# A change to a kernel

A Trainium2 kernel in Tile for eight cores. Each change is traced through the code before it is run; then its result is given, and at the end why.

## The inputs

From the reference program:

~~~python
D_MODEL = 1024
BATCH = 1
SEQ = 1024
DEPTH = 1
D_MIX = D_MODEL
CONF_WIDTH = D_MIX // 2
CONF_HEADS = 8
SCONV_WIDTH = D_MIX - CONF_WIDTH
SCONV_HEADS = 8
CONF_KERNEL = 31
SCONV_KERNEL = 3
D_IN = 2 * CONF_WIDTH + 3 * SCONV_WIDTH
N_GROUPS = 4
EXPERTS_PER_GROUP = 4
N_EXPERTS = N_GROUPS * EXPERTS_PER_GROUP
TOP_K_IN_GROUP = 2
D_EXPERT = 256
D_PLE = 256
LN_EPS = 1e-5
ALPHA = (2.0 * DEPTH) ** 0.25
BETA = (8.0 * DEPTH) ** -0.25
kernel_name = "hybrid_conformer_shortconv_hiermoe_deepnorm"
_drawn_inputs = setup_float32
def setup_float32(seed: int = 0) -> dict:
    key = jax.random.key(0)
    ks = jax.random.split(key, 32)
    f32 = jnp.float32
    nrm = lambda k, shape, s: jax.random.normal(k, shape, f32) * s
    L = DEPTH
    return {
        "x": nrm(ks[0], (BATCH, SEQ, D_MODEL), 1.0),
        "p": nrm(ks[1], (DEPTH, BATCH, SEQ, D_PLE), 1.0),
        "ln_in_g": 1.0 + nrm(ks[2], (D_MODEL,), 0.02),
        "ln_in_b": nrm(ks[3], (D_MODEL,), 0.02),
        "w_in": nrm(ks[4], (L, D_MODEL, D_IN), D_MODEL ** -0.5),
        "b_in": nrm(ks[5], (L, D_IN), 0.02),
        "conf_dw_w": nrm(ks[6], (L, CONF_KERNEL, CONF_WIDTH), CONF_KERNEL ** -0.5),
        "conf_dw_b": nrm(ks[7], (L, CONF_WIDTH), 0.02),
        "conf_ln_g": 1.0 + nrm(ks[8], (L, CONF_WIDTH), 0.02),
        "conf_ln_b": nrm(ks[9], (L, CONF_WIDTH), 0.02),
        "sc_w": nrm(ks[10], (L, SCONV_KERNEL, SCONV_WIDTH), SCONV_KERNEL ** -0.5),
        "sc_b": nrm(ks[11], (L, SCONV_WIDTH), 0.02),
        "w_out": nrm(ks[12], (L, D_MIX, D_MODEL), BETA * D_MIX ** -0.5),
        "b_out": nrm(ks[13], (L, D_MODEL), 0.02),
        "ln1_g": 1.0 + nrm(ks[14], (L, D_MODEL), 0.02),
        "ln1_b": nrm(ks[15], (L, D_MODEL), 0.02),
        "w_rg": nrm(ks[16], (L, D_MODEL, N_GROUPS), D_MODEL ** -0.5),
        "b_rg": nrm(ks[17], (L, N_GROUPS), 0.01),
        "w_re": nrm(ks[18], (L, D_MODEL, N_EXPERTS), D_MODEL ** -0.5),
        "b_re": nrm(ks[19], (L, N_EXPERTS), 0.01),
        "w_gate": nrm(ks[20], (L, N_EXPERTS, D_MODEL, D_EXPERT), D_MODEL ** -0.5),
        "w_up": nrm(ks[21], (L, N_EXPERTS, D_MODEL, D_EXPERT), D_MODEL ** -0.5),
        "w_down": nrm(ks[22], (L, N_EXPERTS, D_EXPERT, D_MODEL), BETA * D_EXPERT ** -0.5),
        "w_pg": nrm(ks[23], (L, D_MODEL, D_MODEL), D_MODEL ** -0.5),
        "b_pg": nrm(ks[24], (L, D_MODEL), 0.02),
        "w_pp": nrm(ks[25], (L, D_PLE, D_MODEL), BETA * D_PLE ** -0.5),
        "ln2_g": 1.0 + nrm(ks[26], (L, D_MODEL), 0.02),
        "ln2_b": nrm(ks[27], (L, D_MODEL), 0.02),
    }
def setup_float32(seed=0):
    import zlib
    import numpy as np
    out = dict(_drawn_inputs(seed))
    spreads = {}
    factors = {'b_in': 3.606,
     'conf_dw_b': 5.188,
     'conf_ln_g': 17.868,
     'conf_ln_b': 36.539,
     'sc_b': 24.813,
     'b_out': 11.309,
     'b_rg': 24.644,
     'b_re': 26.659,
     'b_pg': 29.752,
     'ln2_g': 22.386,
     'ln2_b': 24.661}
    for name, (base, spread) in spreads.items():
        noise = np.random.default_rng([zlib.crc32(name.encode()), seed]).standard_normal(out[name].shape)
        drawn = base * np.exp(spread * noise) if base else spread * noise
        out[name] = __import__('jax').numpy.asarray(drawn.astype(out[name].dtype))
    for name, factor in factors.items():
        out[name] = (out[name] * factor).astype(out[name].dtype)
    return out
def setup_inputs():
    return {k: jnp.asarray(v).astype(jnp.bfloat16) for k, v in setup_float32(0).items()}
~~~

## The kernel

This version passes the check below. Parts that the changes do not touch are left out, as marked.

~~~python
# ... lines 1 to 6 stand in the diff
ALU = mybir.AluOpType
AX = mybir.AxisListType
ALPHA = 2.0 ** 0.25
EPS = 1e-5
GROUPS = [list(range(8))]
def input_shard_spec():
    quad = ("core_b", "hbm")
    return {
        "conf_dw_w": (None, None, quad),
        "conf_dw_b": (None, quad),
        "sc_w": (None, None, quad),
        "sc_b": (None, quad),
        "w_gate": (None, None, None, "hbm"),
        "w_up": (None, None, None, "hbm"),
        "w_down": (None, None, "hbm", None),
    }
def kernel(tc, ins, outs):
    nc = tc.nc
    out = outs[0]
    pid = nc.partition_id()
    half = pid // 4
# ... lines 28 to 33 stand in the diff
        x_t = [sb1.tile([128, 1024], BF, name=f"x{t}") for t in range(4)]
        x_halo = sb1.tile([32, 1024], BF, name="xhalo")
        x_own = sb1.tile([128, 1024], BF, name="xown")
        lnw = sb.tile([128, 2, 8], BF, name="lnw")
        nc.scalar.dma_start(out=lnw[:, 0, :], in_=ins["ln_in_g"][:].rearrange("(p c) -> p c", p=128))
        nc.scalar.dma_start(out=lnw[:, 1, :], in_=ins["ln_in_b"][:].rearrange("(p c) -> p c", p=128))
        for t in range(4):
            nc.sync.dma_start(out=x_t[t][:], in_=x2[bass.ds(half * 512 + t * 128, 128), :])
        nc.sync.dma_start(out=x_halo[:], in_=x2[bass.ds(half * 480, 32), :])
        dww = sb.tile([34, 128], BF, name="dww")
        nc.scalar.dma_start(out=dww[0:31, :], in_=ins["conf_dw_w"][0])
        nc.scalar.dma_start(out=dww[31:34, :], in_=ins["sc_w"][0])
        w_in = sb1.tile([128, 8, 5, 128], BF, name="w_in")
        win_v = ins["w_in"][0].rearrange("(p c) (k n) -> p c k n", p=128, k=5)
        for k in (1, 0, 3, 4, 2):
            nc.scalar.dma_start(out=w_in[:, :, k, :], in_=win_v[:, :, k, bass.ds(quad * 128, 128)])
        vec = sb.tile([8, 128], BF, name="vec")
        nc.gpsimd.dma_start(out=vec[0:5, :], in_=ins["b_in"][0].rearrange("(k n) -> k n", k=5)[:, bass.ds(quad * 128, 128)])
        nc.gpsimd.dma_start(out=vec[5:6, :], in_=ins["conf_dw_b"][:, :])
        nc.gpsimd.dma_start(out=vec[6:7, :], in_=ins["sc_b"][:, :])
        cvec = sb.tile([8, 128], BF, name="cvec")
        nc.gpsimd.dma_start(out=cvec[0:4, :], in_=ins["conf_ln_g"][0].rearrange("(k n) -> k n", k=4))
        nc.gpsimd.dma_start(out=cvec[4:8, :], in_=ins["conf_ln_b"][0].rearrange("(k n) -> k n", k=4))
        x_own_v = x2.rearrange("(h r i) d -> h r i d", h=2, r=8)
        p_own = sb.tile([128, 256], BF, name="pown")
        p_own_v = ins["p"][0, 0].rearrange("(h r i) d -> h r i d", h=2, r=8)
        for h in range(2):
            nc.sync.dma_start(out=x_own[h * 64:(h + 1) * 64, :], in_=x_own_v[h, bass.ds(pid, 1), :, :].rearrange("a i d -> (a i) d"))
            nc.sync.dma_start(out=p_own[h * 64:(h + 1) * 64, :], in_=p_own_v[h, bass.ds(pid, 1), :, :].rearrange("a i d -> (a i) d"))
        hf_tab = nc.inline_tensor(np.array([[0.0]] * 4 + [[1.0]] * 4, dtype=np.float32), name="hf_tab")
        hflag = sb.tile([128, 1], F32, name="hflag")
        nc.sync.dma_start(out=hflag[:], in_=hf_tab[bass.ds(pid, 1), :].broadcast_to([128, 1]))
        w_out = sb.tile([128, 8, 1024], BF, name="w_out")
        nc.sync.dma_start(out=w_out[:], in_=ins["w_out"][0].rearrange("(c p) d -> p c d", p=128))
        bc = sb.tile([128, 5, 1024], BF, name="bc")
        for i, k in enumerate(["b_out", "ln1_g", "ln1_b", "ln2_g", "ln2_b"]):
            nc.sync.dma_start(out=bc[:, i, :], in_=ins[k][0:1, :].broadcast_to([128, 1024]))
        inb = sb.tile([128, 2, 1024], BF, name="inb")
        nc.sync.dma_start(out=inb[:, 0, :], in_=ins["ln_in_g"][:].unsqueeze(0).broadcast_to([128, 1024]))
        nc.sync.dma_start(out=inb[:, 1, :], in_=ins["ln_in_b"][:].unsqueeze(0).broadcast_to([128, 1024]))
        ln1v = sb.tile([128, 2, 8], BF, name="ln1v")
        nc.sync.dma_start(out=ln1v[:, 0, :], in_=ins["ln1_g"][0].rearrange("(p c) -> p c", p=128))
        nc.sync.dma_start(out=ln1v[:, 1, :], in_=ins["ln1_b"][0].rearrange("(p c) -> p c", p=128))
        w_r = sb.tile([128, 8, 20], BF, name="w_r")
        nc.sync.dma_start(out=w_r[:, :, 0:4], in_=ins["w_rg"][0].rearrange("(p c) n -> p c n", p=128))
        nc.sync.dma_start(out=w_r[:, :, 4:20], in_=ins["w_re"][0].rearrange("(p c) n -> p c n", p=128))
        b_r = sb.tile([128, 20], BF, name="b_r")
        nc.sync.dma_start(out=b_r[:, 0:4], in_=ins["b_rg"][0:1, :].broadcast_to([128, 4]))
        nc.sync.dma_start(out=b_r[:, 4:20], in_=ins["b_re"][0:1, :].broadcast_to([128, 16]))
        wg = sb.tile([128, 4, 8, 128], BF, name="wg")
        wu = sb.tile([128, 4, 8, 128], BF, name="wu")
        wd = sb.tile([128, 4, 1024], BF, name="wd")
        for dst, nm in ((wg, "w_gate"), (wu, "w_up")):
            v = ins[nm][0].rearrange("(g e) (p c) f -> e p g c f", g=4, p=128)
            for g in range(4):
                nc.sync.dma_start(out=dst[:, g], in_=v[bass.ds(exp_i, 1), :, g].rearrange("a p c f -> (a p) c f"))
        vd = ins["w_down"][0].rearrange("(g e) f d -> e f g d", g=4)
        nc.sync.dma_start(out=wd[:], in_=vd[bass.ds(exp_i, 1)].rearrange("a f g d -> (a f) g d"))
        w_pp = sb.tile([128, 2, 1024], BF, name="w_pp")
        nc.sync.dma_start(out=w_pp[:], in_=ins["w_pp"][0].rearrange("(p c) d -> p c d", p=128))
        w_pg = sb.tile([128, 8, 1024], BF, name="w_pg")
        nc.sync.dma_start(out=w_pg[:], in_=ins["w_pg"][0].rearrange("(p c) d -> p c d", p=128))
        b_pg = sb.tile([1, 1024], BF, name="b_pg")
        nc.sync.dma_start(out=b_pg[:], in_=ins["b_pg"][0:1, :])
        idf = sb.tile([128, 128], F32, name="idf")
        nc.vector.memset(idf[:], 0.0)
        nc.gpsimd.affine_select(out=idf[:], in_=idf[:], compare_op=ALU.not_equal, fill=1.0, base=0,
                                pattern=[[-1, 128]], channel_multiplier=1)
        ident = sb.tile([128, 128], BF, name="ident")
        nc.vector.tensor_copy(out=ident[:], in_=idf[:])
        ones_f = sb.tile([128, 128], F32, name="ones_f")
        nc.vector.memset(ones_f[:], 1.0)
        ones_b = sb.tile([128, 128], BF, name="ones_b")
        nc.vector.memset(ones_b[:], 1.0)
        mhalf = sb.tile([128, 1], F32, name="mhalf")
        nc.vector.memset(mhalf[:], -0.5)
        def rstd_of(var, name):
            ve = wk.tile([128, 1], F32, name=name + "_ve", tag="ve", bufs=4)
            n = var.shape[0]
            nc.vector.tensor_scalar(out=ve[0:n], in0=var, scalar1=EPS, scalar2=None, op0=ALU.add)
            rs = wk.tile([128, 1], F32, name=name + "_rs", tag="rs", bufs=4)
            nc.gpsimd.tensor_tensor(out=rs[0:n], in0=ve[0:n], in1=mhalf[0:n], op=ALU.pow)
            return rs
        def ln_rows(src, n, name, out_t):
            st = wk.tile([128, 2, 6], F32, name=name + "_st", tag="st", bufs=4)
            for q in range(2):
                nc.vector.bn_stats(out=st[0:n, q, :], in_=src[0:n, q * 512:(q + 1) * 512])
            mv = wk.tile([128, 2], F32, name=name + "_mv", tag="mv", bufs=4)
            nc.vector.bn_aggr(out=mv[0:n], in_=st[0:n].rearrange("p a b -> p (a b)"))
            rs = rstd_of(mv[0:n, 1:2], name)
            nc.vector.tensor_scalar(out=out_t[0:n], in0=src[0:n], scalar1=mv[0:n, 0:1], scalar2=rs[0:n],
                                    op0=ALU.subtract, op1=ALU.mult)
# ... lines 126 to 129 left out
        cvT = sb.tile([128, 8], F32, name="cvT")
        dwT = sb.tile([128, 34], F32, name="dwT")
        diag = sb1.tile([128, 34, 128], BF, name="diag")
        send = sb.tile([128, 8, 2, 64], BF, name="send")
        a_ext = sb1.tile([128, 544], BF, name="a_ext")
        u_ext = sb1.tile([128, 544], BF, name="u_ext")
        with tc.psum_pool(name="ps1", bufs=1) as ps:
            tw = ps.tile([128, 512], BF, name="tw", tag="tp", bufs=3)
            nc.tensor.transpose(out=tw[:, 0:34], in_=dww[0:34, :], identity=ident[0:34, 0:34])
            nc.vector.tensor_copy(out=dwT[:], in_=tw[:, 0:34])
            tv = ps.tile([128, 512], BF, name="tv", tag="tp", bufs=3)
            nc.tensor.transpose(out=tv[:, 0:7], in_=vec[0:7, :], identity=ident[0:7, 0:7])
            nc.tensor.transpose(out=tv[:, 8:16], in_=cvec[0:8, :], identity=ident[0:8, 0:8])
            nc.vector.tensor_copy(out=vT[:, 0:7], in_=tv[:, 0:7])
            nc.vector.tensor_copy(out=cvT[:], in_=tv[:, 8:16])
            for k in range(34):
                nc.vector.tensor_scalar(out=diag[:, k, :], in0=ident[:], scalar1=dwT[:, k:k + 1], scalar2=None, op0=ALU.mult)
            xh = [sb1.tile([128, 1024], BF, name=f"xh{t}") for t in range(4)]
            xh_h = sb1.tile([32, 1024], BF, name="xh_h")
            for t in range(4):
                ln_rows(x_t[t], 128, f"l{t}", xh[t])
            ln_rows(x_halo, 32, "lh", xh_h)
            for c in range(8):
                tp = ps.tile([128, 512], BF, name=f"tp{c}", tag="tp", bufs=3)
                for t in range(4):
                    nc.tensor.transpose(out=tp[:, t * 128:(t + 1) * 128], in_=xh[t][:, c::8], identity=ident[:])
                if c % 2:
                    nc.vector.tensor_scalar(out=xT[:, c, 32:544], in0=tp[:], scalar1=lng[:, 0, c:c + 1],
                                            scalar2=lng[:, 1, c:c + 1], op0=ALU.mult, op1=ALU.add)
                else:
                    nc.scalar.activation(out=xT[:, c, 32:544], in_=tp[:], func=ACT.Identity,
                                         bias=lng[:, 1, c:c + 1], scale=lng[:, 0, c:c + 1])
            tph = ps.tile([128, 8, 32], BF, name="tph", tag="tp", bufs=3)
            for c in range(8):
                nc.tensor.transpose(out=tph[:, c, :], in_=xh_h[0:32, c::8], identity=ident[0:32, 0:32])
            for c in range(8):
                nc.vector.tensor_scalar(out=xT[:, c, 0:32], in0=tph[:, c, :], scalar1=lng[:, 0, c:c + 1],
                                        scalar2=lng[:, 1, c:c + 1], op0=ALU.mult, op1=ALU.add)
            def proj(k, halo):
                pm = ps.tile([128, 512], F32, name=f"pm{k}", tag="mm", bufs=3)
                ph = ps.tile([128, 512], F32, name=f"ph{k}", tag="mh", bufs=2) if halo else None
                for c in range(8):
                    nc.tensor.matmul(pm[:], w_in[:, c, k, :], xT[:, c, 32:544], start=(c == 0), stop=(c == 7))
                if halo:
                    for c in range(8):
                        nc.tensor.matmul(ph[:, 0:32], w_in[:, c, k, :], xT[:, c, 0:32], start=(c == 0), stop=(c == 7))
                return pm, ph
            sig = sb1.tile([128, 544], BF, name="sig")
            pm, ph = proj(1, True)
            nc.scalar.activation(out=sig[:, 32:544], in_=pm[:], func=ACT.Sigmoid, bias=vT[:, 1:2])
            nc.scalar.activation(out=sig[:, 0:32], in_=ph[:, 0:32], func=ACT.Sigmoid, bias=vT[:, 1:2])
            pm, ph = proj(0, True)
            nc.vector.scalar_tensor_tensor(out=a_ext[:, 32:544], in0=pm[:], scalar=vT[:, 0:1], in1=sig[:, 32:544], op0=ALU.add, op1=ALU.mult)
            nc.vector.scalar_tensor_tensor(out=a_ext[:, 0:32], in0=ph[:, 0:32], scalar=vT[:, 0:1], in1=sig[:, 0:32], op0=ALU.add, op1=ALU.mult)
            nc.vector.tensor_scalar(out=a_ext[:, 0:32], in0=a_ext[:, 0:32], scalar1=hflag[:], scalar2=None, op0=ALU.mult)
            csb = sb1.tile([128, 544], BF, name="csb")
            pm, ph = proj(3, True)
            nc.scalar.activation(out=csb[:, 32:544], in_=pm[:], func=ACT.Identity, bias=vT[:, 3:4])
            nc.scalar.activation(out=csb[:, 0:32], in_=ph[:, 0:32], func=ACT.Identity, bias=vT[:, 3:4])
            pm, ph = proj(4, True)
            nc.vector.scalar_tensor_tensor(out=u_ext[:, 32:544], in0=pm[:], scalar=vT[:, 4:5], in1=csb[:, 32:544], op0=ALU.add, op1=ALU.mult)
            nc.vector.scalar_tensor_tensor(out=u_ext[:, 0:32], in0=ph[:, 0:32], scalar=vT[:, 4:5], in1=csb[:, 0:32], op0=ALU.add, op1=ALU.mult)
            nc.vector.tensor_scalar(out=u_ext[:, 0:32], in0=u_ext[:, 0:32], scalar1=hflag[:], scalar2=None, op0=ALU.mult)
            bsb = sb1.tile([128, 512], F32, name="bsb")
            pm, ph = proj(2, False)
            nc.scalar.activation(out=bsb[:], in_=pm[:], func=ACT.Identity, bias=vT[:, 2:3])
            pc = ps.tile([128, 512], F32, name="pc", tag="mm", bufs=3)
            for k in range(31):
                nc.tensor.matmul(pc[:], diag[:, k, :], a_ext[:, 2 + k:514 + k], start=(k == 0), stop=(k == 30))
            nc.scalar.activation(out=send[:, :, 0, :], in_=pc[:].rearrange("p (s i) -> p s i", s=8), func=ACT.Identity, bias=vT[:, 5:6])
            pq = ps.tile([128, 512], F32, name="pq", tag="mm", bufs=3)
            for k in range(3):
# ... lines 202 to 215 stand in the diff
        nc.vector.tensor_tensor(out=xo[:], in0=xo[:], in1=inb[:, 1, :], op=ALU.add)
        nc.vector.scalar_tensor_tensor(out=xo[:], in0=xo[:], scalar=ALPHA, in1=bc[:, 0, :], op0=ALU.mult, op1=ALU.add)
# ... lines 218 to 402 stand in the diff
        sb2_cm.__exit__(None, None, None)
~~~

## The check

Each version is built for the chip and then run in the instruction-level simulator with its race detector on. The run must end, and the outputs must be finite and agree with the reference within bounds. A version can fail by a data race, a semaphore race, a deadlock, NaN or inf, wrong values, a read of memory that it has not written, or a refusal by the build. The simulator fills memory that was never written with NaN and refuses most reads of bytes that still belong to an earlier tile. Tile gives a tile its slot at its first write; tiles of one tag take their slots in the order in which the code first writes them, while other ready work may be reordered; a deadlock over slots is found when the kernel is built. The race detector takes semaphore waits and drains, with what follows from them, as order. Queue order serves between TensorE's matmuls and transposes, except in the row-tile case below; on another engine it does not order a compute instruction's write after an earlier compute instruction's read, whatever the distance. It also counts as data races, when nothing orders them, two engines on one PSUM bank and 32-partition quadrant, reads included; two matmuls from different row tiles of one tiling mode into one bank and quadrant; and two Pool instructions in which different Q7 cores both read or both write the same 16 partitions, the cores being counted from each operand's start partition. A wait on an engine's compute instruction covers its earlier compute instructions. Most reads of SBUF or PSUM bytes last written under another tensor's name are refused, padding included.

## Change 1, to the kernel above

~~~diff
--- before.py
+++ after.py
@@ -1,6 +1,12 @@
 import numpy as np
 import concourse.bass as bass
 from concourse import mybir
+from concourse.libnrt import (
+    TRN2_NUM_CORES_PER_NODE as NODE,
+    PhysicalAddress,
+    get_dma_mask_from_physical,
+    logical_to_physical_core_id,
+)
 BF = mybir.dt.bfloat16
 F32 = mybir.dt.float32
 ACT = mybir.ActivationFunctionType
@@ -28,6 +34,7 @@
     quad = pid % 4
     exp_i = pid // 2
     sb1_cm = tc.sbuf_pool(name="sb1", bufs=1)
+    sb2_cm = None
     with tc.sbuf_pool(name="sb", bufs=1) as sb, tc.sbuf_pool(name="wk", bufs=2) as wk:
         sb1 = sb1_cm.__enter__()
         x2 = ins["x"][0]
@@ -202,14 +209,13 @@
                 nc.tensor.matmul(pq[:], diag[:, 31 + k, :], u_ext[:, 30 + k:542 + k], start=(k == 0), stop=(k == 2))
             nc.vector.scalar_tensor_tensor(out=send[:, :, 1, :], in0=pq[:].rearrange("p (s i) -> p s i", s=8), scalar=vT[:, 6:7],
                                            in1=bsb[:].rearrange("p (s i) -> p s i", s=8), op0=ALU.add, op1=ALU.mult)
-        def exchange(dst, src, pattern, gather):
+        def exchange(dst, src, pattern):
             with tc.collective(replica_groups=GROUPS, shared_outs=[dst[:]], sems=1) as cc:
                 (sem,) = cc.sems
-                kw = {"repeat": pattern} if gather else {"rearrange": pattern}
-                inc = cc.remote_dma_broadcast_einops(dst[:], src[:], remote_sem=sem, **kw)
+                inc = cc.remote_dma_broadcast_einops(dst[:], src[:], remote_sem=sem, rearrange=pattern)
                 cc.wait_inc(sem, inc, acquire=[dst[:]])
         recv = sb.tile([128, 8, 2, 64], BF, name="recv")
-        exchange(recv, send, "R p S k i -> S p R k i", False)
+        exchange(recv, send, "R p S k i -> S p R k i")
         xo = sb.tile([128, 1024], F32, name="xo")
         ln_rows(x_own, 128, "lo", xo)
         nc.vector.tensor_tensor(out=xo[:], in0=xo[:], in1=inb[:, 0, :], op=ALU.mult)
@@ -218,185 +224,234 @@
         sb1_cm.__exit__(None, None, None)
         sb2_cm = tc.sbuf_pool(name="sb2", bufs=1, reuse_waits="tile")
         sb2 = sb2_cm.__enter__()
-        xh1 = sb.tile([128, 1024], F32, name="xh1")
+        xh1 = sb2.tile([128, 1024], F32, name="xh1")
         xh1b = sb.tile([128, 1024], BF, name="xh1b")
-        x1T_ = sb.tile([128, 1024], BF, name="x1T")
+        x1T_ = sb.tile([128, 8, 128], BF, name="x1T")
         comb8 = sb.tile([128, 8, 4], F32, name="comb8")
         x1pre = sb.tile([128, 1024], F32, name="x1pre")
-        ppsb = sb.tile([128, 1024], F32, name="ppsb")
-        with tc.psum_pool(name="ps2", bufs=1) as ps:
-            A = sb.tile([128, 4, 2, 64], BF, name="A")
-            nc.vector.tensor_copy(out=A[:].rearrange("p g h i -> p h g i"), in_=recv[:, :, 0, :].rearrange("p (h g) i -> p h g i", h=2))
-            Av = A[:].rearrange("p g h i -> p g (h i)")
-            S = sb.tile([128, 4, 128], BF, name="S")
-            nc.gpsimd.tensor_copy(out=S[:].rearrange("p g (h i) -> p h g i", h=2), in_=recv[:, :, 1, :].rearrange("p (h g) i -> p h g i", h=2))
-            A2 = sb.tile([128, 4, 128], F32, name="A2")
-            nc.scalar.activation(out=A2[:], in_=Av, func=ACT.Square)
-            pst = ps.tile([128, 2], F32, name="pst", tag="pst")
-            for g in range(4):
-                nc.tensor.matmul(pst[:, 0:1], Av[:, g, :], ones_b[:, 0:1], start=(g == 0), stop=(g == 3))
-            for g in range(4):
-                nc.tensor.matmul(pst[:, 1:2], A2[:, g, :], ones_f[:, 0:1], start=(g == 0), stop=(g == 3))
-            m2 = sb.tile([128, 4], F32, name="m2")
-            nc.vector.tensor_scalar(out=m2[:, 0:2], in0=pst[:], scalar1=1.0 / 512, scalar2=None, op0=ALU.mult)
-            nc.vector.tensor_tensor(out=m2[:, 2:3], in0=m2[:, 0:1], in1=m2[:, 0:1], op=ALU.mult)
-            nc.vector.tensor_tensor(out=m2[:, 3:4], in0=m2[:, 1:2], in1=m2[:, 2:3], op=ALU.subtract)
-            rsc = rstd_of(m2[:, 3:4], "cln")
-            nmr = sb.tile([128, 1], F32, name="nmr")
-            nc.vector.scalar_tensor_tensor(out=nmr[:], in0=m2[:, 0:1], scalar=-1.0, in1=rsc[:], op0=ALU.mult, op1=ALU.mult)
-            dg = sb.tile([128, 2, 128], F32, name="dg")
-            nc.vector.tensor_scalar(out=dg[:, 0, :], in0=idf[:], scalar1=rsc[:], scalar2=None, op0=ALU.mult)
-            nc.vector.tensor_scalar(out=dg[:, 1, :], in0=idf[:], scalar1=nmr[:], scalar2=None, op0=ALU.mult)
-            pbc = ps.tile([128, 2, 128], F32, name="pbc", tag="pbc")
-            nc.tensor.matmul(pbc[:].rearrange("p a t -> p (a t)"), ones_f[:], dg[:].rearrange("p a t -> p (a t)"), start=True, stop=True)
-            Y = sb.tile([128, 4, 128], F32, name="Y")
-            nc.vector.tensor_tensor(out=Y[:], in0=Av, in1=pbc[:, 0:1, :].broadcast_to([128, 4, 128]), op=ALU.mult)
-            nc.vector.tensor_tensor(out=Y[:], in0=Y[:], in1=pbc[:, 1:2, :].broadcast_to([128, 4, 128]), op=ALU.add)
-            M = sb.tile([128, 4, 128], BF, name="M")
-            for g in range(4):
-                nc.scalar.activation(out=M[:, g, :], in_=Y[:, g, :], func=ACT.Silu, bias=cvT[:, 4 + g:5 + g], scale=cvT[:, g:g + 1])
-            ptp = ps.tile([128, 2, 128], BF, name="ptp", tag="ptp")
-            for c in range(2):
-                nc.tensor.transpose(out=ptp[:, c, :], in_=p_own[:, c::2], identity=ident[:])
-            pT = sb.tile([128, 2, 128], BF, name="pT")
-            nc.vector.tensor_copy(out=pT[:], in_=ptp[:])
-            po = [ps.tile([128, 512], F32, name=f"po{n}", tag=f"po{n}") for n in range(2)]
-            for n in range(2):
+        ppsb = sb2.tile([128, 1024], F32, name="ppsb")
+        l1v = sb.tile([128, 2, 8], F32, name="l1v")
+        nc.gpsimd.tensor_copy(out=l1v[:], in_=ln1v[:])
+        x1all = sb.tile([128, 8, 1024], BF, name="x1all")
+        comb = sb.tile([128, 8, 4], F32, name="comb")
+        comb_rel = sb.tile([128, 8, 4], F32, name="comb_rel")
+        hT = sb2.tile([128, 8, 4, 128], BF, name="hT")
+        pe_id = nc.tensor.partition_id()
+        act_id = nc.scalar.partition_id()
+        pool_id = nc.gpsimd.partition_id()
+        def stats(src_halves, name):
+            st = wk.tile([128, len(src_halves), 6], F32, name=name + "_st", tag="st", bufs=4)
+            for q, s_ in enumerate(src_halves):
+                nc.vector.bn_stats(out=st[:, q, :], in_=s_)
+            mv = wk.tile([128, 2], F32, name=name + "_mv", tag="mv", bufs=4)
+            nc.vector.bn_aggr(out=mv[:], in_=st[:].rearrange("p a b -> p (a b)"))
+            rs = rstd_of(mv[:, 1:2], name)
+            nmr = wk.tile([128, 1], F32, name=name + "_nmr", tag="nmr", bufs=4)
+            nc.vector.scalar_tensor_tensor(out=nmr[:], in0=mv[:, 0:1], scalar=-1.0, in1=rs[:], op0=ALU.mult, op1=ALU.mult)
+            return mv, rs, nmr
+        with tc.collective(replica_groups=GROUPS, shared_outs=[x1all[:], comb[:]], sems=2) as cc:
+            with tc.psum_pool(name="ps2", bufs=1) as ps:
+                pcv = ps.tile([128, 4, 128], F32, name="pcv", tag="pcv")
                 for g in range(4):
-                    nc.tensor.matmul(po[n][:], S[:, g, :], w_out[:, 4 + g, n * 512:(n + 1) * 512], start=(g == 0), stop=False)
-            for n in range(2):
+                    nc.tensor.matmul(pcv[:, g, :], recv[:, g::4, 0, :], ident[:], start=True, stop=True)
+                po = [ps.tile([128, 512], F32, name=f"po{n}", tag=f"po{n}") for n in range(2)]
+                for n in range(2):
+                    for g in range(4):
+                        nc.tensor.matmul(po[n][:], recv[:, g::4, 1, :], w_out[:, 4 + g, n * 512:(n + 1) * 512], start=(g == 0), stop=False)
+                mvc, rsc, nmc = stats([pcv[:].rearrange("p g c -> p (g c)")], "cln")
+                xn = sb.tile([128, 4, 128], BF, name="xn")
+                nc.vector.tensor_scalar(out=xn[:, 0:2], in0=pcv[:, 0:2], scalar1=mvc[:, 0:1], scalar2=rsc[:], op0=ALU.subtract, op1=ALU.mult)
+                nc.scalar.activation(out=xn[:, 2:4], in_=pcv[:, 2:4], func=ACT.Identity, bias=nmc[:], scale=rsc[:])
+                pm_ = ps.tile([128, 4, 128], BF, name="pmt", tag="pmt")
+                M = sb.tile([128, 4, 128], BF, name="M")
                 for g in range(4):
-                    nc.tensor.matmul(po[n][:], M[:, g, :], w_out[:, g, n * 512:(n + 1) * 512], start=False, stop=(g == 3))
-            for n in range(2):
-                nc.vector.tensor_tensor(out=x1pre[:, n * 512:(n + 1) * 512], in0=po[n][:], in1=xo[:, n * 512:(n + 1) * 512], op=ALU.add)
-            ln_rows(x1pre, 128, "l1", xh1)
-            nc.scalar.activation(out=xh1b[:], in_=xh1[:], func=ACT.Copy)
-            l1v = sb.tile([128, 2, 8], F32, name="l1v")
-            nc.vector.tensor_copy(out=l1v[:], in_=ln1v[:])
-            x1Tf = sb2.tile([128, 8, 128], F32, name="x1Tf")
-            for q in range(2):
-                tx = ps.tile([128, 4, 128], F32, name=f"tx{q}", tag="tx", bufs=2)
-                for c in range(4):
-                    nc.tensor.transpose(out=tx[:, c, :], in_=xh1[:, q * 4 + c::8], identity=idf[:])
-                gb = l1v[:, 0, q * 4:q * 4 + 4].unsqueeze(2).broadcast_to([128, 4, 128])
-                bb = l1v[:, 1, q * 4:q * 4 + 4].unsqueeze(2).broadcast_to([128, 4, 128])
-                nc.vector.tensor_tensor(out=x1Tf[:, q * 4:q * 4 + 4, :], in0=tx[:], in1=gb, op=ALU.mult)
-                nc.vector.tensor_tensor(out=x1Tf[:, q * 4:q * 4 + 4, :], in0=x1Tf[:, q * 4:q * 4 + 4, :], in1=bb, op=ALU.add)
-            nc.scalar.activation(out=x1T_[:], in_=x1Tf[:].rearrange("p c t -> p (c t)"), func=ACT.Copy)
-            w_rf = sb.tile([128, 8, 20], F32, name="w_rf")
-            nc.vector.tensor_copy(out=w_rf[:], in_=w_r[:])
-            pl = ps.tile([128, 20], F32, name="pl", tag="pst")
-            for c in range(8):
-                nc.tensor.matmul(pl[:], x1Tf[:, c, :], w_rf[:, c, :], start=(c == 0), stop=(c == 7))
-            lg = sb.tile([128, 20], F32, name="lg")
-            nc.vector.tensor_tensor(out=lg[:], in0=pl[:], in1=b_r[:], op=ALU.add)
-            gm = sb.tile([128, 1], F32, name="gm")
-            nc.vector.tensor_reduce(out=gm[:], in_=lg[:, 0:4], axis=AX.X, op=ALU.max)
-            ngm = sb.tile([128, 1], F32, name="ngm")
-            nc.vector.tensor_scalar(out=ngm[:], in0=gm[:], scalar1=-1.0, scalar2=None, op0=ALU.mult)
-            ge = sb.tile([128, 4], F32, name="ge")
-            gs = sb.tile([128, 1], F32, name="gs")
-            nc.scalar.activation(out=ge[:], in_=lg[:, 0:4], func=ACT.Exp, bias=ngm[:], accum_out=gs[:])
-            oh = sb.tile([128, 4], F32, name="oh")
-            nc.vector.tensor_scalar(out=oh[:], in0=lg[:, 0:4], scalar1=gm[:], scalar2=None, op0=ALU.is_ge)
-            pen = sb.tile([128, 4], F32, name="pen")
-            nc.vector.tensor_scalar(out=pen[:], in0=oh[:], scalar1=1e30, scalar2=-1e30, op0=ALU.mult, op1=ALU.add)
-            em = sb.tile([128, 4, 4], F32, name="em")
-            nc.vector.tensor_tensor(out=em[:], in0=lg[:, 4:20].rearrange("p (g e) -> p g e", g=4),
-                                    in1=pen[:].unsqueeze(2).broadcast_to([128, 4, 4]), op=ALU.add)
-            emf = em[:].rearrange("p g e -> p (g e)")
-            t8 = sb.tile([128, 8], F32, name="t8")
-            nc.vector.max(out=t8[:], in_=emf)
-            nv1 = sb.tile([128, 1], F32, name="nv1")
-            nc.vector.tensor_scalar(out=nv1[:], in0=t8[:, 0:1], scalar1=-1.0, scalar2=None, op0=ALU.mult)
-            ee = sb.tile([128, 16], F32, name="ee")
-            nc.scalar.activation(out=ee[:], in_=emf, func=ACT.Exp, bias=nv1[:])
-            e2 = sb.tile([128, 1], F32, name="e2")
-            nc.scalar.activation(out=e2[:], in_=t8[:, 1:2], func=ACT.Exp, bias=nv1[:])
-            den = sb.tile([128, 1], F32, name="den")
-            nc.vector.scalar_tensor_tensor(out=den[:], in0=e2[:], scalar=1.0, in1=gs[:], op0=ALU.add, op1=ALU.mult)
-            rden = sb.tile([128, 1], F32, name="rden")
-            nc.vector.reciprocal(out=rden[:], in_=den[:])
-            sel = sb.tile([128, 16], F32, name="sel")
-            nc.vector.tensor_scalar(out=sel[:], in0=emf, scalar1=t8[:, 1:2], scalar2=rden[:], op0=ALU.is_ge, op1=ALU.mult)
-            cmb = sb.tile([128, 4, 4], F32, name="cmb")
-            nc.vector.tensor_tensor(out=cmb[:].rearrange("p g e -> p (g e)"), in0=sel[:], in1=ee[:], op=ALU.mult)
-            for s in range(2):
-                nc.vector.tensor_copy(out=comb8[:].rearrange("p (e s) g -> p s e g", s=2)[:, s], in_=cmb[:].rearrange("p g e -> p e g"))
-        x1all = sb.tile([128, 8, 1024], BF, name="x1all")
-        exchange(x1all, x1T_, "R p f -> S p R f", True)
-        comb = sb.tile([128, 8, 4], F32, name="comb")
-        exchange(comb, comb8, "R p S g -> S p R g", False)
+                    nc.tensor.transpose(out=pm_[:, g, :], in_=xn[:, g, :], identity=ident[:])
+                for g in range(4):
+                    nc.scalar.activation(out=M[:, g, :], in_=pm_[:, g, :], func=ACT.Silu, bias=cvT[:, 4 + g:5 + g], scale=cvT[:, g:g + 1])
+                ptp = ps.tile([128, 2, 128], BF, name="ptp", tag="ptp")
+                for c in range(2):
+                    nc.tensor.transpose(out=ptp[:, c, :], in_=p_own[:, c::2], identity=ident[:])
+                pT = sb.tile([128, 2, 128], BF, name="pT")
+                nc.vector.tensor_copy(out=pT[:], in_=ptp[:])
+                st1 = wk.tile([128, 2, 6], F32, name="st1")
+                for n in range(2):
+                    sl = slice(n * 512, (n + 1) * 512)
+                    for g in range(4):
+                        nc.tensor.matmul(po[n][:], M[:, g, :], w_out[:, g, sl], start=False, stop=(g == 3))
+                    nc.vector.tensor_tensor(out=x1pre[:, sl], in0=po[n][:], in1=xo[:, sl], op=ALU.add)
+                    nc.vector.bn_stats(out=st1[:, n, :], in_=x1pre[:, sl])
+                mv1 = wk.tile([128, 2], F32, name="mv1")
+                nc.vector.bn_aggr(out=mv1[:], in_=st1[:].rearrange("p a b -> p (a b)"))
+                rs1 = rstd_of(mv1[:, 1:2], "l1")
+                nm1 = wk.tile([128, 1], F32, name="nm1")
+                nc.vector.scalar_tensor_tensor(out=nm1[:], in0=mv1[:, 0:1], scalar=-1.0, in1=rs1[:], op0=ALU.mult, op1=ALU.mult)
+                nc.vector.tensor_scalar(out=xh1b[:, 0:512], in0=x1pre[:, 0:512], scalar1=mv1[:, 0:1], scalar2=rs1[:], op0=ALU.subtract, op1=ALU.mult)
+                nc.scalar.activation(out=xh1b[:, 512:1024], in_=x1pre[:, 512:1024], func=ACT.Identity, bias=nm1[:], scale=rs1[:])
+                for q in range(2):
+                    tx = ps.tile([128, 4, 128], BF, name=f"tx{q}", tag="tx", bufs=2)
+                    for c in range(4):
+                        nc.tensor.transpose(out=tx[:, c, :], in_=xh1b[:, q * 4 + c::8], identity=ident[:])
+                    for c in range(4):
+                        k = q * 4 + c
+                        if q:
+                            nc.scalar.activation(out=x1T_[:, k, :], in_=tx[:, c, :], func=ACT.Identity, bias=l1v[:, 1, k:k + 1], scale=l1v[:, 0, k:k + 1])
+                        else:
+                            nc.vector.tensor_scalar(out=x1T_[:, k, :], in0=tx[:, c, :], scalar1=l1v[:, 0, k:k + 1], scalar2=l1v[:, 1, k:k + 1], op0=ALU.mult, op1=ALU.add)
+                inc = cc.remote_dma_broadcast_einops(x1all[:], x1T_[:].rearrange("p c t -> p (c t)"), remote_sem=cc.sems[0], repeat="R p f -> S p R f")
+                cc.wait_inc(cc.sems[0], inc, acquire=[x1all[:]])
+                pl = ps.tile([128, 20], F32, name="pl", tag="pl")
+                for c in range(8):
+                    nc.tensor.matmul(pl[:], x1T_[:, c, :], w_r[:, c, :], start=(c == 0), stop=(c == 7))
+                lg = sb.tile([128, 20], F32, name="lg")
+                nc.vector.tensor_tensor(out=lg[:], in0=pl[:], in1=b_r[:], op=ALU.add)
+                gm = sb.tile([128, 1], F32, name="gm")
+                nc.vector.tensor_reduce(out=gm[:], in_=lg[:, 0:4], axis=AX.X, op=ALU.max)
+                ngm = sb.tile([128, 1], F32, name="ngm")
+                nc.vector.tensor_scalar(out=ngm[:], in0=gm[:], scalar1=-1.0, scalar2=None, op0=ALU.mult)
+                ge = sb.tile([128, 4], F32, name="ge")
+                gs = sb.tile([128, 1], F32, name="gs")
+                nc.scalar.activation(out=ge[:], in_=lg[:, 0:4], func=ACT.Exp, bias=ngm[:], accum_out=gs[:])
+                oh = sb.tile([128, 4], F32, name="oh")
+                nc.vector.tensor_scalar(out=oh[:], in0=lg[:, 0:4], scalar1=gm[:], scalar2=None, op0=ALU.is_ge)
+                pen = sb.tile([128, 4], F32, name="pen")
+                nc.vector.tensor_scalar(out=pen[:], in0=oh[:], scalar1=1e30, scalar2=-1e30, op0=ALU.mult, op1=ALU.add)
+                em = sb.tile([128, 4, 4], F32, name="em")
+                nc.vector.tensor_tensor(out=em[:], in0=lg[:, 4:20].rearrange("p (g e) -> p g e", g=4),
+                                        in1=pen[:].unsqueeze(2).broadcast_to([128, 4, 4]), op=ALU.add)
+                emf = em[:].rearrange("p g e -> p (g e)")
+                t8 = sb.tile([128, 8], F32, name="t8")
+                nc.vector.max(out=t8[:], in_=emf)
+                nv1 = sb.tile([128, 1], F32, name="nv1")
+                nc.vector.tensor_scalar(out=nv1[:], in0=t8[:, 0:1], scalar1=-1.0, scalar2=None, op0=ALU.mult)
+                ee = sb.tile([128, 16], F32, name="ee")
+                nc.scalar.activation(out=ee[:], in_=emf, func=ACT.Exp, bias=nv1[:])
+                e2 = sb.tile([128, 1], F32, name="e2")
+                nc.scalar.activation(out=e2[:], in_=t8[:, 1:2], func=ACT.Exp, bias=nv1[:])
+                den = sb.tile([128, 1], F32, name="den")
+                nc.vector.scalar_tensor_tensor(out=den[:], in0=e2[:], scalar=1.0, in1=gs[:], op0=ALU.add, op1=ALU.mult)
+                rden = sb.tile([128, 1], F32, name="rden")
+                nc.vector.reciprocal(out=rden[:], in_=den[:])
+                sel = sb.tile([128, 16], F32, name="sel")
+                nc.vector.tensor_scalar(out=sel[:], in0=emf, scalar1=t8[:, 1:2], scalar2=rden[:], op0=ALU.is_ge, op1=ALU.mult)
+                cmb = sb.tile([128, 4, 4], F32, name="cmb")
+                nc.vector.tensor_tensor(out=cmb[:].rearrange("p g e -> p (g e)"), in0=sel[:], in1=ee[:], op=ALU.mult)
+                for s in range(2):
+                    nc.vector.tensor_copy(out=comb8[:].rearrange("p (e s) g -> p s e g", s=2)[:, s], in_=cmb[:].rearrange("p g e -> p e g"))
+                inc = cc.remote_dma_broadcast_einops(comb[:], comb8[:], remote_sem=cc.sems[1], rearrange="R p S g -> S p R g")
+                cc.wait_inc(cc.sems[1], inc, acquire=[comb[:]])
+            nc.gpsimd.tensor_copy(out=comb_rel[:, 0:1, :], in_=comb8[:, bass.ds(pool_id, 1), :])
+            for i in range(1, 8):
+                nc.gpsimd.tensor_copy(out=comb_rel[:, i:i + 1, :], in_=comb[:, bass.ds((pool_id + i) % 8, 1), :])
         ax1 = sb2.tile([128, 1024], F32, name="ax1")
+        nc.gpsimd.tensor_scalar(out=xh1[:], in0=x1pre[:], scalar1=mv1[:, 0:1], scalar2=rs1[:], op0=ALU.subtract, op1=ALU.mult)
         nc.gpsimd.tensor_tensor(out=ax1[:], in0=xh1[:], in1=bc[:, 1, :], op=ALU.mult)
         nc.gpsimd.tensor_tensor(out=ax1[:], in0=ax1[:], in1=bc[:, 2, :], op=ALU.add)
         nc.gpsimd.tensor_scalar(out=ax1[:], in0=ax1[:], scalar1=ALPHA, scalar2=None, op0=ALU.mult)
-        ysend = sb2.tile([128, 8, 1024], BF, name="ysend")
         with tc.psum_pool(name="ps3", bufs=1) as ps:
-            for n in range(2):
-                pp = ps.tile([128, 512], F32, name=f"pp{n}", tag=f"y{n}")
-                for c in range(2):
-                    nc.tensor.matmul(pp[:], pT[:, c, :], w_pp[:, c, n * 512:(n + 1) * 512], start=(c == 0), stop=(c == 1))
-                nc.vector.tensor_copy(out=ppsb[:, n * 512:(n + 1) * 512], in_=pp[:])
             for r in range(8):
                 pgt = ps.tile([128, 512], F32, name=f"pgt{r}", tag="pgt", bufs=2)
                 put = ps.tile([128, 512], F32, name=f"put{r}", tag="put", bufs=2)
                 for w, dst in ((wg, pgt), (wu, put)):
                     for c in range(8):
-                        nc.tensor.matmul(dst[:].rearrange("p (g f) -> p g f", g=4), x1all[:, r, c * 128:(c + 1) * 128], w[:, :, c, :], start=(c == 0), stop=(c == 7))
+                        if r == 0:
+                            lhsT = x1T_[:, c, :]
+                        else:
+                            lhsT = x1all[:, bass.ds((pe_id + r) % 8, 1), c * 128:(c + 1) * 128].rearrange("p a t -> p (a t)")
+                        nc.tensor.matmul(dst[:].rearrange("p (g f) -> p g f", g=4), lhsT, w[:, :, c, :], start=(c == 0), stop=(c == 7))
                 sg = wk.tile([128, 4, 128], F32, name="sg")
                 nc.scalar.activation(out=sg[:].rearrange("p g f -> p (g f)"), in_=pgt[:], func=ACT.Silu)
                 hh = wk.tile([128, 4, 128], BF, name="hh")
                 for g in range(4):
-                    nc.vector.scalar_tensor_tensor(out=hh[:, g, :], in0=put[:, g * 128:(g + 1) * 128], scalar=comb[:, r, g:g + 1], in1=sg[:, g, :], op0=ALU.mult, op1=ALU.mult)
+                    nc.vector.scalar_tensor_tensor(out=hh[:, g, :], in0=put[:, g * 128:(g + 1) * 128], scalar=comb_rel[:, r, g:g + 1], in1=sg[:, g, :], op0=ALU.mult, op1=ALU.mult)
                 pht = ps.tile([128, 4, 128], BF, name=f"pht{r}", tag="pht", bufs=2)
                 for g in range(4):
                     nc.tensor.transpose(out=pht[:, g, :], in_=hh[:, g, :], identity=ident[:])
-                hT = wk.tile([128, 4, 128], BF, name="hT")
-                nc.vector.tensor_copy(out=hT[:], in_=pht[:])
+                nc.scalar.activation(out=hT[:, bass.ds((act_id + r) % 8, 1)].rearrange("p a g t -> p (a g) t"), in_=pht[:], func=ACT.Copy)
+        NQ = 4
+        ys = [sb2.tile([128, 8, 2, 128], BF, name=f"ys{q}") for q in range(NQ)]
+        yr = [sb2.tile([128, 2, 128], BF, name=f"yr{q}") for q in range(NQ)]
+        r_f = sb2.tile([128, 1024], F32, name="r_f")
+        rT = sb2.tile([128, 8, 128], BF, name="rT")
+        gt = sb2.tile([128, 1024], F32, name="gt")
+        z = sb2.tile([128, 1024], F32, name="z")
+        zh = sb2.tile([128, 1024], BF, name="zh")
+        res = sb2.tile([128, 1024], BF, name="res")
+        with tc.psum_pool(name="ps4", bufs=1) as ps:
+            pg = [ps.tile([128, 512], F32, name=f"pg{n}", tag=f"pg{n}") for n in range(2)]
+            for n in range(2):
+                nc.tensor.matmul(pg[n][:], ones_b[0:1, :], b_pg[0:1, n * 512:(n + 1) * 512], start=True, stop=False)
+            def down(q):
+                for cc_ in range(2):
+                    c = 2 * q + cc_
+                    for th in range(2):
+                        py = ps.tile([128, 4, 128], F32, name=f"py{c}{th}", tag="py", bufs=4)
+                        for g in range(4):
+                            nc.tensor.matmul(py[:], wd[:, g, c::8], hT[:, th * 4:th * 4 + 4, g, :], start=(g == 0), stop=(g == 3))
+                        if th:
+                            nc.vector.tensor_copy(out=ys[q][:, 4:8, cc_, :], in_=py[:])
+                        else:
+                            nc.scalar.activation(out=ys[q][:, 0:4, cc_, :], in_=py[:], func=ACT.Copy)
+                with tc.collective(replica_groups=GROUPS, shared_ins=[ys[q][:]], shared_outs=[yr[q][:]], sems=1) as cc:
+                    inc = cc.remote_dma_broadcast_einops(yr[q][:], ys[q][:], remote_sem=cc.sems[0], reduce="R p S c t -> S p c t", op=ALU.add)
+                    cc.wait_inc(cc.sems[0], inc, acquire=[yr[q][:]], acquire_for_writing=[ys[q][:]])
+            def gate(q):
+                nc.vector.scalar_tensor_tensor(out=rT[:, 2 * q:2 * q + 2, :], in0=x1T_[:, 2 * q:2 * q + 2, :], scalar=ALPHA, in1=yr[q][:], op0=ALU.mult, op1=ALU.add)
+                pyt = ps.tile([128, 2, 128], BF, name=f"pyt{q}", tag="pyt", bufs=2)
+                for c in range(2):
+                    nc.tensor.transpose(out=pyt[:, c, :], in_=yr[q][:, c, :], identity=ident[:])
                 for n in range(2):
-                    py = ps.tile([128, 512], F32, name=f"py{r}{n}", tag=f"y{n}")
-                    for g in range(4):
-                        nc.tensor.matmul(py[:], hT[:, g, :], wd[:, g, n * 512:(n + 1) * 512], start=(g == 0), stop=(g == 3))
-                    if n:
-                        nc.vector.tensor_copy(out=ysend[:, r, 512:1024], in_=py[:])
-                    else:
-                        nc.scalar.activation(out=ysend[:, r, 0:512], in_=py[:], func=ACT.Copy)
-        yall = sb2.tile([128, 8, 1024], BF, name="yall")
-        exchange(yall, ysend, "R p S f -> S p R f", False)
-        res = sb.tile([128, 1024], BF, name="res")
-        with tc.psum_pool(name="ps4", bufs=1) as ps:
-            r_f = sb2.tile([128, 1024], F32, name="r_f")
-            r_b = sb2.tile([128, 1024], BF, name="r_b")
+                    for c in range(2):
+                        nc.tensor.matmul(pg[n][:], rT[:, 2 * q + c, :], w_pg[:, 2 * q + c, n * 512:(n + 1) * 512], start=False, stop=(q == NQ - 1 and c == 1))
+                rv = r_f[:].rearrange("t (p c) -> t c p", c=8)[:, 2 * q:2 * q + 2, :]
+                av = ax1[:].rearrange("t (p c) -> t c p", c=8)[:, 2 * q:2 * q + 2, :]
+                nc.vector.tensor_tensor(out=rv, in0=pyt[:], in1=av, op=ALU.add)
+            down(0)
+            down(1)
+            down(2)
+            gate(0)
+            down(3)
             for n in range(2):
-                pr = ps.tile([128, 512], F32, name=f"pr{n}", tag=f"pr{n}")
-                for s in range(8):
-                    nc.tensor.matmul(pr[:], ident[:], yall[:, s, n * 512:(n + 1) * 512], start=(s == 0), stop=(s == 7))
-                nc.vector.tensor_tensor(out=r_f[:, n * 512:(n + 1) * 512], in0=pr[:], in1=ax1[:, n * 512:(n + 1) * 512], op=ALU.add)
-                nc.scalar.activation(out=r_b[:, n * 512:(n + 1) * 512], in_=r_f[:, n * 512:(n + 1) * 512], func=ACT.Copy)
-            rT = sb2.tile([128, 8, 128], BF, name="rT")
-            for q in range(2):
-                tr = ps.tile([128, 4, 128], BF, name=f"tr{q}", tag="tr", bufs=2)
-                for c in range(4):
-                    nc.tensor.transpose(out=tr[:, c, :], in_=r_b[:, q * 4 + c::8], identity=ident[:])
-                nc.vector.tensor_copy(out=rT[:, q * 4:q * 4 + 4, :], in_=tr[:])
-            gt = sb2.tile([128, 1024], F32, name="gt")
-            z = sb2.tile([128, 1024], F32, name="z")
+                pp = ps.tile([128, 4, 128], F32, name=f"pp{n}", tag="py", bufs=4)
+                ppf = pp[:].rearrange("p a b -> p (a b)")
+                for c in range(2):
+                    nc.tensor.matmul(ppf, pT[:, c, :], w_pp[:, c, n * 512:(n + 1) * 512], start=(c == 0), stop=(c == 1))
+                nc.vector.tensor_copy(out=ppsb[:, n * 512:(n + 1) * 512], in_=ppf)
+            gate(1)
+            gate(2)
+            gate(3)
+            st2 = wk.tile([128, 2, 6], F32, name="st2")
             for n in range(2):
                 sl = slice(n * 512, (n + 1) * 512)
-                pg = ps.tile([128, 512], F32, name=f"pg{n}", tag=f"pg{n}")
-                nc.tensor.matmul(pg[:], ones_b[0:1, :], b_pg[0:1, sl], start=True, stop=False)
-                for c in range(8):
-                    nc.tensor.matmul(pg[:], rT[:, c, :], w_pg[:, c, sl], start=False, stop=(c == 7))
-                nc.scalar.activation(out=gt[:, sl], in_=pg[:], func=ACT.Sigmoid)
+                nc.scalar.activation(out=gt[:, sl], in_=pg[n][:], func=ACT.Sigmoid)
                 nc.vector.tensor_tensor(out=z[:, sl], in0=gt[:, sl], in1=ppsb[:, sl], op=ALU.mult)
                 nc.vector.tensor_tensor(out=z[:, sl], in0=z[:, sl], in1=r_f[:, sl], op=ALU.add)
-            zh = sb2.tile([128, 1024], BF, name="zh")
-            ln_rows(z, 128, "l2", zh)
-            nc.vector.tensor_tensor(out=zh[:], in0=zh[:], in1=bc[:, 3, :], op=ALU.mult)
-            nc.vector.tensor_tensor(out=res[:], in0=zh[:], in1=bc[:, 4, :], op=ALU.add)
+                nc.vector.bn_stats(out=st2[:, n, :], in_=z[:, sl])
+            mv2 = wk.tile([128, 2], F32, name="mv2")
+            nc.vector.bn_aggr(out=mv2[:], in_=st2[:].rearrange("p a b -> p (a b)"))
+            rs2 = rstd_of(mv2[:, 1:2], "l2")
+            nm2 = wk.tile([128, 1], F32, name="nm2")
+            nc.vector.scalar_tensor_tensor(out=nm2[:], in0=mv2[:, 0:1], scalar=-1.0, in1=rs2[:], op0=ALU.mult, op1=ALU.mult)
+            nc.scalar.activation(out=zh[:, 512:1024], in_=z[:, 512:1024], func=ACT.Identity, bias=nm2[:], scale=rs2[:])
+            nc.vector.tensor_scalar(out=zh[:, 0:512], in0=z[:, 0:512], scalar1=mv2[:, 0:1], scalar2=rs2[:], op0=ALU.subtract, op1=ALU.mult)
+            for n in range(2):
+                sl = slice(n * 512, (n + 1) * 512)
+                nc.vector.tensor_tensor(out=zh[:, sl], in0=zh[:, sl], in1=bc[:, 3, sl], op=ALU.mult)
+                nc.vector.tensor_tensor(out=res[:, sl], in0=zh[:, sl], in1=bc[:, 4, sl], op=ALU.add)
         oall = sb.tile([128, 8, 1024], BF, name="oall", tag="x1all")
-        exchange(oall, res, "R p f -> S p R f", True)
+        nc.gpsimd.memset(oall[:], 0.0)
+        with tc.collective(replica_groups=GROUPS, shared_outs=[oall[:]], sems=1) as cc:
+            for arm in tc.SwitchCoreId([mybir.EngineType.Pool]):
+                rank = arm.logical % 8
+                dst_phys = logical_to_physical_core_id(arm.logical % NODE - rank, arm.node_id_4, trn_type="TRN2")
+                mask = get_dma_mask_from_physical(arm.pa.phys, dst_phys)
+                pa = PhysicalAddress.from_phys(dst_phys)
+                cc.remote_dma(oall[:, rank, :], res[:], remote_sem=cc.sems[0], pid=pa.pnc, routing_id=pa.rid, dma_engine_mask=mask)
+                total = 0
+                if rank == 0:
+                    for k in range(8):
+                        ph = logical_to_physical_core_id(arm.logical % NODE + k, arm.node_id_4, trn_type="TRN2")
+                        total += bin(get_dma_mask_from_physical(ph, dst_phys)).count("1")
+                    cc.wait_inc(cc.sems[0], total, acquire=[oall[:]])
         ov = out[0].rearrange("(h r i) d -> h i r d", h=2, r=8)
         for h in range(2):
             (nc.sync if h else nc.scalar).dma_start(out=ov[h], in_=oall[h * 64:(h + 1) * 64, :, :])
~~~

### Trace

1. The hunks in order.
   - Imports: core-id helpers for the final send.
   - `sb2_cm = None` is a placeholder.
   - `exchange` loses its `gather` branch. Only `recv` still uses it.
   - `xh1`, `ppsb` and `res` move to `sb2`; `x1T_` becomes [128,8,128]; `comb_rel` and `hT` [128,8,4,128] are new.
   - ps2: transposed conformer LN, bf16 router input, and two sends inside one two-semaphore collective.
   - ps3: ranks are visited relative to the own core, with dynamic indices.
   - ps4: the down projection goes in four chunks `ys[q]`, `yr[q]`, with a reducing collective each; `pg[n]` stays open throughout.
   - End: `oall` takes the tag `x1all`, is zeroed, and receives only on rank 0.

2. Pool lifetimes. `sb2_cm = None` is overwritten by `tc.sbuf_pool(name="sb2", ...)` before `sb2_cm.__exit__`. `xo` reads `x_own` before `sb1_cm.__exit__`, so nothing printed reads sb1 later. sb2 holds xh1 4, ppsb 4, hT 8, ax1 4, ys 16, yr 2, r_f 4, rT 2, gt 4, z 4, zh 2, res 2 = 56 KiB. The old sb2 had 4+4+16+16+4+2+2+4+4+2 = 58 KiB. sb loses A, S, A2, Y, dg, w_rf, xh1, ppsb, res and gains xn (1 KiB) and comb_rel. Space shrinks.

3. PSUM banks. ps2: pcv, po0, po1, pmt, ptp, tx ×2, pl = 8. ps3: pgt 2, put 2, pht 2 = 6. ps4: pg0, pg1, py 4, pyt 2 = 8. Every tile is at most 2 KiB, and `pp` borrows `py`. Each fits exactly or with room.

4. Is the conformer transpose right? `pcv[:, g, :] = recv[:, g::4, 0, :].T @ ident` takes R = g and g+4, i.e. halves 0 and 1, 64 tokens each, so 128 rows. Those rows match `x_own`, loaded as h*64+i. The columns are the 128 channels of quad g. Each g uses `start=True` in one bank, which clears the bits of the whole bank. No group adds a second matmul, and the Trainium skill's PSUM page says only bits are cleared, not data. All four blocks survive.

5. Do the open `po` groups suffer? `po[n]` starts at g=0 with the short-conv half and closes later with M. The pcv starts come before, and the transposes between go to pmt and ptp; these are other banks, and po0 and po1 have one each. `bn_stats` over 512 columns gives mean and variance over all conformer channels. `xn` comes from VectorE blocks 0-1 and ScalarE blocks 2-3. Both read bank pcv, on which Tile's bank tracking orders two engines. ScalarE uses `nmc` = -mean*rs, which equals the subtract-multiply form. Silu then takes cvT per channel on the transposed `pm_`. The values agree.

6. Router precision. `x1T_` is bf16 and multiplies bf16 `w_r`; the old path kept x1Tf in fp32. Could routing flip? Rounding of about 2^-9 relative per feature moves a logit of order one by a few thousandths at most, so only near-tied tokens could flip. Inputs to `x1pre` already pass through bf16 M, recv and xT. A small number of tokens may differ; the bounds are not printed. A modest risk remains here.

7. LN1 layout. `xh1b[:, k::8]` selects d = p*8+k, with l1v[:, :, k] from `(p c)`. Both halves of xh1b are written, columns 0:512 by VectorE and 512:1024 by ScalarE, before the strided transposes read it. q=0 fills k=0..3 and q=1 fills k=4..7.

8. Who writes `x1all` and `comb` before their reads? Each core sends flattened `x1T_` with `repeat`, then `wait_inc(..., acquire=[x1all[:]])`. comb has its own semaphore `cc.sems[1]`, so increments of one send cannot meet the other wait. No `wait_inc` precedes the x1all send in this block, and the earlier one, on `recv`, counts sends that each core issues ahead of it, so the printed order shows no cycle between cores.

9. Relative ranks, core 3. r=0: x1T_, comb_rel[:,0] = comb8[:,3], hT slot 3. r=5: x1all slot 0, comb_rel[:,5] = comb[:,0], hT slot 0. r=7: slot 2 everywhere. All eight hT slots are filled once, under hT's name. comb8 index S = 2e+s matches `exp_i = pid // 2`, and the own entry equals the one sent to itself. Pool reads SBUF only, so its operands are legal.

10. Pool's `xh1` uses x1pre, mv1 and rs1. After `l1`, tag `rs` (4 buffers) is next taken only by `l2`, and `mv1` has a tag of its own. No scalar is overwritten. `ax1` then chains on Pool through Tile's dependencies.

11. Down projection. `py[d, rank, t] = wd[:, g, c::8].T @ hT[:, th*4:th*4+4, g, :]`: K=128, M=128, N=512. For c=2q+cc_, th=0 and th=1 fill ranks 0-3 and 4-7 of `ys[q]`. q=0 covers c 0,1 and q=3 covers 6,7. The reduction leaves `yr[q]` [p, c, t], the sum over R. Does a concurrent DMA accumulate lose addends? The Trainium skill's DMA page warns that unordered accumulates into the same bytes lose writes. The call hands over both ys (`shared_ins`) and yr, and waits for both; `acquire_for_writing=[ys[q][:]]` suggests that the helper handles the readers. Its descriptors are not printed, so the inner order is unseen, and no printed line makes independent accumulates.

12. Gate. rT = ALPHA*x1T_ + yr in d-major form. `w_pg` chunk c uses the same `(p c)` split. `pg[n]` starts once with the bias and stops at q=3, c=1; nothing else starts in its bank. `pyt` returns yr to token rows, and `t (p c) -> t c p` puts both r_f and ax1 at d=p*8+c. Four gates cover c=0..7 before z reads r_f. `tensor_tensor` has one PSUM input, as VectorE requires. `pp` is copied out before ppsb is read.

13. `py` rotation: each down makes four tiles, each evacuated by VectorE or ScalarE without waiting on a collective. `ys` and `yr` are separate per q, so reuse cannot tie chunks together. gate(0) sits before down(3) and needs only sends already issued. No slot cycle is visible.

14. Final gather. `oall` takes x1all's slot; its first write is the memset, behind PE's last x1all read, and it fills every byte under the new name. Remote writes follow the collective over `shared_outs=[oall[:]]`. On rank 0, eight senders write columns 0..7 and `total` sums the mask bits of the same source/destination pairs that the senders use, k=0 included. One semaphore and one full wait leave no partial threshold.

15. Ranks 1..7 receive nothing, so their `ov` stores zeros where each formerly stored the full result. Is that wrong values? `rank == 0` and the memset show that one core's output is meant to be the complete one. Which core's `out` is compared is not printed, so the lines cannot close this; it stays as the largest risk.

16. Forecast. No certain fault emerged. Remaining risks are the zero outputs on ranks 1..7, the reducing DMA's unseen order, and bf16 routing. The riskiest new access is the remote write into reused `oall`, closed by the memset before the collective and `cc.wait_inc(cc.sems[0], total, acquire=[oall[:]])`. A pass is expected.

Verdict before the run: it passes the check (chance of passing: 69 in 100).

### Result

The version was refused by the build.

~~~text
AssertionError: matmul: the stationary operand (lhsT) lowers to [[1024, 128], [512, 2], [1, 64]], which must be a [K, M] pattern with exactly one free dimension (got 3 dims including the partition dim); slice or rearrange lhsT so its free dims merge (the compiler back end: "RHS AP can only have one free dimension")
~~~

## Trying a fix

The message gives the stationary operand as [[1024, 128], [512, 2], [1, 64]], where one free dimension is allowed. In `recv` [128, 8, 2, 64] a partition row is 1024 elements and one R is 128. Change 1 passes `recv[:, g::4, 0, :]` as lhsT of `pcv`, so R = g and g+4 stand 4*128 = 512 apart, with 64 tokens each. Since 512 is not 64, the dims cannot merge. `recv[:, g::4, 1, :]` in the `po` matmul has the same shape and needs the same cure. A repair can supply 128 adjacent tokens per g, in h-major order. Two copies before the matmuls, into tiles laid out g, h, i, do so. They leave the exchange and the transposed LN alone; other printed lhsT operands have one free dimension.

~~~diff
--- before.py
+++ after.py
@@ -252,11 +252,15 @@
         with tc.collective(replica_groups=GROUPS, shared_outs=[x1all[:], comb[:]], sems=2) as cc:
             with tc.psum_pool(name="ps2", bufs=1) as ps:
+                A = sb.tile([128, 4, 128], BF, name="A")
+                nc.vector.tensor_copy(out=A[:].rearrange("p g (h i) -> p h g i", h=2), in_=recv[:, :, 0, :].rearrange("p (h g) i -> p h g i", h=2))
+                S = sb.tile([128, 4, 128], BF, name="S")
+                nc.gpsimd.tensor_copy(out=S[:].rearrange("p g (h i) -> p h g i", h=2), in_=recv[:, :, 1, :].rearrange("p (h g) i -> p h g i", h=2))
                 pcv = ps.tile([128, 4, 128], F32, name="pcv", tag="pcv")
                 for g in range(4):
-                    nc.tensor.matmul(pcv[:, g, :], recv[:, g::4, 0, :], ident[:], start=True, stop=True)
+                    nc.tensor.matmul(pcv[:, g, :], A[:, g, :], ident[:], start=True, stop=True)
                 po = [ps.tile([128, 512], F32, name=f"po{n}", tag=f"po{n}") for n in range(2)]
                 for n in range(2):
                     for g in range(4):
-                        nc.tensor.matmul(po[n][:], recv[:, g::4, 1, :], w_out[:, 4 + g, n * 512:(n + 1) * 512], start=(g == 0), stop=False)
+                        nc.tensor.matmul(po[n][:], S[:, g, :], w_out[:, 4 + g, n * 512:(n + 1) * 512], start=(g == 0), stop=False)
                 mvc, rsc, nmc = stats([pcv[:].rearrange("p g c -> p (g c)")], "cln")
                 xn = sb.tile([128, 4, 128], BF, name="xn")
~~~

`A[:, g, :]` and `S[:, g, :]` each lower to a single run of 128, and R = 4h+g keeps the token order of `x_own`. The tiles cost 1 KiB each in `sb`, less than the change freed there, and touch no PSUM. Tile orders the copies after the wait on `recv` and before the matmuls. The refusal came before any simulation, so a fault in the reducing sends, the final gather or the outputs of ranks 1 to 7 may still be hidden. Chance of passing: 66 in 100.

The patched version passed the check.

The run confirms that with `A` and `S` as operands the build accepts the kernel and the outputs stay within the bounds, though the patched version was not run on a chip. The patch cures the fault for the check. It gives up reading `recv` directly: one VectorE and one Pool copy again precede the matmuls. Each rank's 64 tokens are one run, so two matmuls per g, one for each run, are another possible cure, untried.

## Why change 1 failed

The rule that decides the case comes from the build's message: a stationary operand is a [K, M] pattern whose free dims must merge into one. Both matmuls that read `recv` break it, and the message does not say which one it met; it is likely the `pcv` one, issued first. Before the change the matmuls on the received data read `Av[:, g, :]` and `S[:, g, :]`, slices of copies with one free dimension each; the `pcv` matmul is new.

On a chip. The build refuses this version, so no program exists and nothing reaches a chip.

The trace in hindsight. Step 4 went wrong. It quoted `recv[:, g::4, 0, :].T @ ident`, counted "128 rows" and checked their token order, but took for granted that two runs of 64 could be loaded as one stationary operand. Step 5 passed over `recv[:, g::4, 1, :]` in the same way. The removed copies into `A` and `S` were the sign that a repacking had been dropped.

Step 11 left the order inside the reducing send open and was wrong that the call "waits for both". With `reduce=` each receiver pulls its slice from the eight sources, so peers do not accumulate into its bytes unordered. Nor does the call wait: `cc.wait_inc` only declares the count, and this core's later reads and writes of `yr[q]` and later writes of `ys[q]` wait for it.

The bf16 router input and the zeros on ranks 1 to 7, weighed in steps 6 and 15, stand unchanged in the patched version, which met the check's bounds.

To carry over. Wherever a matmul takes a slice as lhsT, write out its steps and counts, above all where a change has removed a repacking copy: the free dims must merge into one, as the message demands.
